# A change to a kernel

A Trainium2 kernel in raw Bass. Each change is traced through the code before it is run; then its result is given, and at the end why.

## The inputs

From the reference program:

~~~python
D_MODEL = 1024
BATCH = 1
SEQ = 512
DEPTH = 1
CHUNK = 64
HEAD_DIM = 64
N_Q_HEADS = 16
N_KV_HEADS = 2
Q_GROUP = N_Q_HEADS // N_KV_HEADS
WINDOW = 128
N_PREV_CHUNKS = WINDOW // CHUNK - 1
ROPE_THETA = 10000.0
D_ATTN_Q = N_Q_HEADS * HEAD_DIM
D_ATTN_KV = N_KV_HEADS * HEAD_DIM
D_RNN = 1280
N_RNN_BLOCKS = 16
RNN_BLOCK = D_RNN // N_RNN_BLOCKS
CONV_WIDTH = 4
RG_C = 8.0
D_IN = D_ATTN_Q + 2 * D_ATTN_KV + 2 * D_RNN
N_EXPERTS = 32
TOP_K = 4
D_EXPERT = 1024
SWIGLU_LIMIT = 7.0
SWIGLU_ALPHA = 1.702
MOE_BLOCK = 128
NORM_EPS = 1e-6
N_MOD = 6
kernel_name = "hybrid_swa_rglru_moe_block"
~~~

The reference program's inputs, by name, type and shape:

~~~text
x: float32 [1, 512, 1024]
c: float32 [1, 1024]
positions: int32 [1, 512]
w_ada: float32 [1, 1024, 6144]
b_ada: float32 [1, 6144]
g_pre_mix: float32 [1, 1024]
g_post_mix: float32 [1, 1024]
g_pre_ffn: float32 [1, 1024]
g_post_ffn: float32 [1, 1024]
w_in: float32 [1, 1024, 3840]
sinks: float32 [1, 16]
conv_w: float32 [1, 4, 1280]
conv_b: float32 [1, 1280]
w_rg_a: float32 [1, 16, 80, 80]
b_rg_a: float32 [1, 16, 80]
w_rg_x: float32 [1, 16, 80, 80]
b_rg_x: float32 [1, 16, 80]
rg_lambda: float32 [1, 1280]
w_branch_attn: float32 [1, 1024, 1024]
w_branch_rnn: float32 [1, 1280, 1024]
w_merge_gate: float32 [1, 1024, 2048]
b_merge_gate: float32 [1, 2048]
w_out: float32 [1, 1024, 1024]
w_router: float32 [1, 1024, 32]
b_router: float32 [1, 32]
w_e1: float32 [1, 32, 1024, 2048]
b_e1: float32 [1, 32, 2048]
w_e2: float32 [1, 32, 1024, 1024]
b_e2: float32 [1, 32, 1024]
~~~

## The kernel

This version passes the check below. Parts that the changes do not touch are left out, as marked.

~~~python
from contextlib import ExitStack
import concourse.bass as bass
from concourse import mybir
ALU = mybir.AluOpType
ACT = mybir.ActivationFunctionType
F32 = mybir.dt.float32
F32R = mybir.dt.float32r
BF16 = mybir.dt.bfloat16
I32 = mybir.dt.int32
U32 = mybir.dt.uint32
AX_X = mybir.AxisListType.X
P = 128
KB = 1024
SEQ, D = 512, 1024
KT = D // P
TT = SEQ // P
CHUNK, HD, NQ, NKV = 64, 64, 16, 2
NC = SEQ // CHUNK
D_RNN, RB, NRB = 1280, 80, 16
MT = D_RNN // P
CONV = 4
NE, TOPK, DE = 32, 4, 1024
LIMIT, ALPHA = 7.0, 1.702
SIG_LIMIT = 0.9999933068838914
# ... lines 25 to 27 left out
N_FIRST = NE - 1
N_LAST = N_BLOCKS - N_FIRST
# ... lines 30 to 35 left out
MS = 12
HS = 4
R_CONVW, R_BMG, R_GPM, R_C, R_CONVB, R_BA, R_BX, R_LAM, R_END = 0, 40, 56, 64, 72, 82, 92, 102, 112
# ... lines 39 to 41 left out
PAIRS = [(k, m) for m in range(MT) for k in gate_pairs(m)]
READY = [[m for m in range(MT) if max(gate_pairs(m)) // 2 == j] for j in range(MT // 2)]
HALF_PAIRS = len(PAIRS) // 2
def gate_pieces():
    out = []
    for q, (k, m) in enumerate(PAIRS[:HALF_PAIRS]):
        for b in range(NRB // 2):
            r0, r1 = max(b * RB, k * P), min((b + 1) * RB, (k + 1) * P)
            c0, c1 = max(b * RB, m * P), min((b + 1) * RB, (m + 1) * P)
# ... lines 51 to 76 left out
WEIGHTS = [n for n, it in enumerate(STREAM) if it[0] != "ada"]
ADAS = [n for n, it in enumerate(STREAM) if it[0] == "ada"]
W_MIX = len(WEIGHTS)
W_RNN, W_BR, W_KV, W_Q, W_MG, W_BA, W_OUT = 0, 10, 22, 23, 27, 31, 35
assert W_OUT + 4 == W_MIX and (W_MIX + 1) % HS == 0
BR_GATE = [WEIGHTS.index(STREAM.index(("mg", D + W * p))) for p in range(4)]
BR_PROJ = [WEIGHTS.index(STREAM.index(("br", p, 0))) for p in range(4)]
# ... lines 84 to 89 left out
class Steps:
    def __init__(self, eng, sem):
        self.eng, self.sem, self.n, self.at = eng, sem, 0, None
    def __call__(self, ins):
        ins.then_inc(self.sem, 1)
        self.n += 1
        return ins
    def wait(self, back=0):
        n = self.n - back
        self.eng.wait_ge(self.sem, n if self.at is None else self.at + n)
    def link(self, ins):
        self(ins)
        self.wait()
def hybrid_block(nc, a, out):
    with ExitStack() as ctx:
        def sem(name):
            return ctx.enter_context(nc.semaphore(name))
# ... lines 107 to 118 left out
        ident = keep("ident", [P, P])
        ones = keep("ones", [P, P])
        iota_f = keep("iota_f", [P, P])
        before = keep("before", [P, P])
# ... lines 123 to 126 left out
        modc = keep("modc", [P, 2, KT])
        small = keep("small", [P, 64])
# ... lines 129 to 132 left out
        topw = keep("topw", [P, TT, TOPK])
        ssq = keep("ssq", [P, 4, TT])
# ... lines 135 to 145 left out
        def z(name, shape, dt, kb):
            return put(name, shape, dt, zone + int(kb * KB))
# ... lines 148 to 151 left out
        hT = [z(f"hT{i}", [P, KT, SEQ], F32R, 16 * i) for i in range(2)]
# ... lines 153 to 155 left out
        xt = z("xt", [P, TT, D], F32, 88)
        rows = z("rows", [P, P], F32, 104)
        htmp = z("htmp", [P, 2, SEQ], F32, 106)
        xjunk = z("xjunk", [P, D], F32, 110)
        acc = [z("acc0", [P, 2 * D], F32, 114), z("acc1", [P, 2 * D], F32, 114), z("acc2", [P, 2 * D], F32, 92)]
        gw = z("gw", [P, 2, len(PAIRS), P], F32, 88)
# ... lines 162 to 183 left out
        hfT = z("hfT", [P, KT, P], F32, 88)
# ... lines 185 to 188 left out
        wr = z("wr", [P, KT, NE], F32, 114)
        brt = z("brt", [P, NE], F32, 115)
        bt16 = z("bt16", [NE, 3 * DE], BF16, 88)
# ... lines 192 to 194 left out
        pick = z("pick", [P, 2, TOPK * TT], F32, 104.75)
        over_f = z("over_f", [P, N_LAST + 2], F32, 105)
        ohe = z("ohe", [P, 2, TOPK * TT, NE], F32, 118)
        oh_slot = z("oh_slot", [P, TOPK * TT, P], F32, 64)
        oh_blk = z("oh_blk", [P, TOPK * TT, 64], F32, 72)
        tabf = z("tabf", [P, 2, 64], F32, 76)
        route = z("route", [P, 40, NE], F32, 98)
        xg = z("xg", [P, D], F32, 64)
        xT = [z(f"xT{i}", [P, KT, P], F32R, 68 + 4 * i) for i in range(2)]
        sg, gmin, ucl = (z(n, [P, 512], F32, 76 + 2 * i) for i, n in enumerate(("sg", "gmin", "ucl")))
        act_h = z("act_h", [P, 2, 512], F32, 82)
        aT = [z(f"aT{i}", [P, KT, P], F32R, 86 + 4 * i) for i in range(2)]
# ... lines 207 to 216 stand in the diff
        yk_d = nc.dram_tensor("yk_d", (SEQ * TOPK, D), F32).ap()
        chunk_in = [sem(f"chunk_in{i}") for i in range(MS)]
        hi_done = sem("hi_done")
        split_done = sem("split_done")
        chunk_used = sem("chunk_used")
        ada_used = sem("ada_used")
        small_in = sem("small_in")
        rows_in = sem("rows_in")
# ... lines 225 to 228 left out
        gw_zero = sem("gw_zero")
# ... lines 230 to 242 left out
        tr_done = sem("tr_done")
        htmp_done = sem("htmp_done")
        hT_hi = sem("hT_hi")
        hT_done = sem("hT_done")
# ... lines 247 to 299 left out
        x2_out = sem("x2_out")
        h2_tr = sem("h2_tr")
        hfT_done = sem("hfT_done")
        lg_ps = sem("lg_ps")
# ... lines 304 to 312 left out
        tab_done = sem("tab_done")
# ... lines 314 to 319 left out
        glu_step = sem("glu_step")
        sg_done = sem("sg_done")
# ... lines 322 to 324 left out
        aT_done = sem("aT_done")
        y_done = sem("y_done")
        y_out = sem("y_out")
# ... lines 328 to 340 stand in the diff
        x_tok = a["x"][0].rearrange("(i p) d -> p i d", p=P)
        def chunk_src(it):
            if it[0] == "ada":
# ... lines 344 to 350 left out
            if it[0] == "br":
                h = MT // 2
                return w_br[it[2] * h * P:(it[2] + 1) * h * P, it[1] * W:(it[1] + 1) * W].rearrange("(k p) n -> p k n", p=P), h
            return w_out[it[1] * 2 * P:(it[1] + 1) * 2 * P, :].rearrange("(k p) n -> p k n", p=P), 2
        def tile_ready(eng, first, t, w):
            if t % 2 == 0:
                eng.wait_ge(first, t // 2 + 1)
            else:
                eng.wait_ge(chunk_used, w + 1)
# ... lines 360 to 365 left out
        def words(it):
            return (MT // 2) * W if it[0] == "br" else CH
# ... lines 368 to 370 left out
        mix_uses = [len([n for n in range(len(STREAM)) if n % RS == i]) if i < RS else 0 for i in range(MS)]
        def slot_free(eng, n):
            if STREAM[n][0] == "ada":
                eng.wait_ge(ada_used, ADAS.index(n) + 1)
            else:
                eng.wait_ge(chunk_used, WEIGHTS.index(n) + 1)
        def expert_src(e, i):
            if i < 8:
                half, what, kk = i // 4, (i // 2) % 2, i % 2
                c0 = what * DE + half * 512
                return w_e1[0, e, kk * 512:(kk + 1) * 512, c0:c0 + 512].rearrange("o (k p) n -> p (o k) n", p=P)
            r0 = (i - 8) * 256
            return w_e2[0, e, r0:r0 + 256, :].rearrange("o (k p) n -> p (o k) n", p=P)
# ... lines 384 to 390 stand in the diff
                              a[("w_rg_a", "w_rg_x")[which]][0, b::NRB // 2, r0 - b * RB:r1 - b * RB, c0 - b * RB:c1 - b * RB]
                              .rearrange("b p n -> p b n")).then_inc(gw_in, 16)
# ... lines 393 to 398 stand in the diff
                src, k = chunk_src(it)
                dst = raw[n % RS][:, 0:words(it)]
                if k is not None:
                    dst = dst.rearrange("p (k n) -> p k n", k=k)
                sp.dma_start(dst, src).then_inc(chunk_in[n % RS], 16)
                if n == KT + RS - 1:
                    load_gate_weights(sp, 0)
            sp.wait_ge(chunk_used, W_BA)
            for i in list(range(RS, 8)) + list(range(RS)) + list(range(8, MS)):
                if i < RS:
                    slot_free(sp, last_use[i])
# ... lines 410 to 422 stand in the diff
                    e = sp.value_load(over_i[0:1, bass.DynSlice(t, 1)], min_val=0, max_val=NE - 1)
# ... lines 424 to 443 stand in the diff
            g = nc.gpsimd
            g.memset(ident[:, :], 0.0).then_inc(consts, 1)
            g.memset(ones[:, :], 1.0).then_inc(consts, 1)
# ... lines 447 to 453 left out
            g.affine_select(out=ident[:, :], in_=ident[:, :], compare_op=ALU.not_equal, fill=1.0, base=0,
                            pattern=[[-1, P]], channel_multiplier=1).then_inc(consts, 1)
            g.iota(asgv[:, :, :], pattern=[[1, TOPK], [P * TOPK, TT]], base=1, channel_multiplier=TOPK,
# ... lines 457 to 464 stand in the diff
            pool.wait_ge(acc_zero, 2)
            pool.dma_start(acc[1][0:1, :], a["b_ada"][0:1, CH:2 * CH]).then_inc(acc_in[1], 16)
            pool.wait_ge(gates_ps, MT)
# ... lines 468 to 474 left out
            pool.wait_ge(tab_done, 1)
# ... lines 476 to 478 left out
            g.memset(small[:, 60:61], 0.0).then_inc(ysb_free, 1)
            pool.wait_ge(xg_zero, 1)
            def gather(at):
                g.tensor_copy(idx_now[:, 0:1], tok_i[:, at:at + 1]).then_inc(idx_done, 1)
# ... lines 483 to 486 left out
            def scatter_dma():
                pool.indirect_dma_start(out=yk_d[:, :], out_offset=bass.IndirectOffsetOnAxis(
                    ap=idx_now[:, 1:2].bitcast(U32), axis=0), in_=ysb[:, :], in_offset=None,
                                        bounds_check=SEQ * TOPK - 1, oob_is_err=False).then_inc(y_out, 16)
# ... lines 491 to 495 left out
            def iteration(b):
# ... lines 497 to 507 left out
                pool.wait_ge(y_out, b * 16 + 16)
                tick(2).then_inc(ysb_free, 1)
            with pool.Fori(0, N_FIRST) as b:
                iteration(b)
            n_last = pool.value_load(over_i[0:1, N_LAST + 1:N_LAST + 2], min_val=1, max_val=N_LAST)
# ... lines 513 to 519 stand in the diff
            s = nc.scalar
            act.dma_start(rows[R_C:R_C + KT, :], a["c"].rearrange("o (r c) -> (o r) c", c=P)).then_inc(rows_in, 16)
# ... lines 522 to 530 stand in the diff
            sk = a["sinks"].rearrange("o (t h) -> h o t", h=2)
            for h in range(2):
                act.dma_start(sink[64 * h:64 * h + 64, :], sk[h].to_broadcast([64, 8]), allow_slow_non_contiguous=True).then_inc(small_in, 16)
            act.dma_start(freq[:, :], a["inv_freq"][:, :]).then_inc(small_in, 16)
            act.wait_ge(cols_done, 1)
            s.activation(small[:, 0:8], cols[:, R_C:R_C + 8], ACT.Exp, scale=-1.0).then_inc(cexp, 1)
            act.wait_ge(x_in, 16)
            for i in range(TT):
                if i:
                    act.wait_ge(ssq_done, i)
                s.activation(xjunk[:, :], xt[:, i, :], ACT.Square, accum_out=ssq[:, 0, i:i + 1]).then_inc(ssq_done, 1)
# ... lines 542 to 550 stand in the diff
                n = WEIGHTS[w]
                c = words(STREAM[n])
                act.wait_ge(chunk_in[n % RS], 16 * (n // RS + 1))
                if w >= HS:
# ... lines 555 to 560 stand in the diff
            load_gate_weights(act, 1)
            act.wait_ge(sp_done, 1)
            def conv_rows(j):
                for m in (2 * j, 2 * j + 1):
# ... lines 565 to 567 left out
                    s.activation(xrp[:, CONV - 1:CONV - 1 + SEQ], ps[:, m % 2, :], ACT.Copy).then_inc(xrp_done, 1)
            def gelu_square(m):
# ... lines 570 to 572 left out
                s.activation(g2[:, m % 2, :], ps[:, 4 + m % 4, :], ACT.Square).then_inc(g2_done, 1)
# ... lines 574 to 577 left out
            for j in range(MT // 2):
                if 2 * j + 2 < MT:
                    conv_rows(j + 1)
                for m in READY[j]:
# ... lines 582 to 590 left out
                    s.activation(th_a[:, :], dec[:, :], ACT.Square).then_inc(a_done, 1)
# ... lines 592 to 600 left out
                    s.activation(rnnT[0][:, m, :], g2[:, m % 2, :], ACT.Copy).then_inc(rnn_hi, 1)
                    if m == READY[j][-1] and j < MT // 2 - 1 or m == MT - 2:
                        round_hi(2 * j + 5)
            act.wait_ge(rnn_lo, MT)
            act.dma_start(scale_f[:, :], a["g_pre_ffn"].to_broadcast([P, D])).then_inc(gpost_in, 16)
# ... lines 606 to 627 left out
            for g_ in range(NKV):
                for h in range(2):
                    s.activation(kT[64 * h:64 * h + 64, g_, :], rot[64 * g_:64 * g_ + 64, 0, :], ACT.Copy).then_inc(kT_done, 1)
            round_hi(W_Q + 1)
            act.wait_ge(chunk_used, W_KV + 1)
            for twice in range(2):
                for bank, b0, nb in ((1, 0, 4), (2, 4, 3)):
                    s.activation(vb[:, b0:b0 + nb, :, twice, :],
                                 ps[:, bank, 0:nb * P].rearrange("p (b g d) -> p b g d", g=NKV, d=HD), ACT.Copy).then_inc(v_done, 1)
# ... lines 637 to 646 left out
            for step_ in range(NU + 3):
                u = step_
                if u < NU:
# ... lines 650 to 654 left out
                    for jj in range(4):
                        s.activation(prob[:, u % 2, jj, 0:n], ps[:, u % 2, jj * P:jj * P + n], ACT.Exp,
                                     bias=small[:, o + jj:o + jj + 1], scale=HD ** -0.5,
                                     accum_out=small[:, 16 + o + jj:17 + o + jj])
                    s.activation(small[:, 32 + o:36 + o], small[:, 4 + o:8 + o], ACT.Exp).then_inc(e_done, 1)
                u = step_ - 2
                if 0 <= u < NU:
# ... lines 662 to 665 left out
                    s.activation(probT[0:n, u % 2, :, :], ps[0:n, 2 + u % 2, :].rearrange("p (j n) -> p j n", n=P), ACT.Copy).then_inc(pT_done, 1)
                u = step_ - 3
                if u >= 0:
                    g_, c = u // NC, u % NC
                    act.wait_ge(o_ps, u + 1)
                    for h in range(2):
                        s.activation(attn[64 * h:64 * h + 64, 4 * g_:4 * g_ + 4, c, 0, :],
                                     ps[64 * h:64 * h + 64, 4 + u % 2, :].rearrange("p (j h q) -> p j h q", h=2, q=CHUNK)[:, :, h, :],
                                     ACT.Copy).then_inc(o_hi, 1)
# ... lines 675 to 683 left out
            for t in range(KT):
                act.wait_ge(mrg_sum, t + 1)
                s.activation(mrgT[0][:, t, :], mtmp[:, t % 2, :], ACT.Copy, scale=0.5).then_inc(mrg_hi, 1)
# ... lines 687 to 693 left out
            act.dma_start(wr[:, :, :], a["w_router"][0].rearrange("(k p) n -> p k n", p=P)).then_inc(bt_in, 16)
            act.dma_start(brt[:, :], a["b_router"].to_broadcast([P, NE])).then_inc(bt_in, 16)
            act.wait_ge(bpart_done, 1)
            act.wait_ge(chunk_used, W_MIX)
            squares = [0]
            def square_sum(src, dst):
                if squares[0]:
                    act.wait_ge(e_ssq, squares[0])
                s.activation(junk[:, :] if len(src.shape) == 2 else junk[:, :].rearrange("p (b n) -> p b n", b=2),
                             src, ACT.Square, accum_out=dst).then_inc(e_ssq, 1)
                squares[0] += 1
                act.wait_ge(e_ssq, squares[0])
            def post_norm(i):
                square_sum(ps[:, 2 * i:2 * i + 2, :], ssq[:, 0, i:i + 1])
                s.activation(ssq[:, 1, i:i + 1], ssq[:, 0, i:i + 1], ACT.Sqrt, bias=eps[:, 0:1], scale=1.0 / D).then_inc(e_rms, 1)
            def pre_norm(i):
                act.wait_ge(x2_done, i + 1)
                square_sum(x2[:, i, :], ssq[:, 2, i:i + 1])
                s.activation(ssq[:, 3, i:i + 1], ssq[:, 2, i:i + 1], ACT.Sqrt, bias=eps[:, 0:1], scale=1.0 / D).then_inc(n_rms, 1)
            def h2_columns(i):
# ... lines 714 to 716 left out
                if i:
                    act.wait_ge(lg_ps, i)
                s.activation(hfT[:, :, :], ps[:, 2 * i:2 * i + 2, :].rearrange("p b (k n) -> p (b k) n", n=P), ACT.Copy).then_inc(hfT_done, 1)
            post_norm(0)
            post_norm(1)
            for i in range(TT):
# ... lines 723 to 725 left out
                if i == TT - 1:
                    act.dma_start(x2_d.rearrange("(i p) d -> p i d", p=P), x2[:, :, :]).then_inc(x2_out, 16)
# ... lines 728 to 731 left out
            for i in range(TT):
                s.activation(topw[:, i, :], topw[:, i, :], ACT.Exp, accum_out=ssq[:, 0, i:i + 1]).then_inc(wexp, 1)
            def hi_x(b, half):
                act.wait_ge(xT_ps, b * 2 + (half + 1))
                s.activation(xT[0][:, 4 * half:4 * half + 4, :], ps[:, 6 + half, :].rearrange("p (k n) -> p k n", n=P), ACT.Copy).then_inc(xT_hi, 1)
            def hi_w(b, i):
                act.wait_ge(chunk_in[i], b * 16 + 16 * (mix_uses[i] + 1))
                act.wait_ge(chunk_used, b * MS + (W_MIX + i - HS + 1))
                s.activation(hi[i % HS][:, :], raw[i][:, :], ACT.Copy).then_inc(hi_done, 1)
            def sigmoid(b, half):
                act.wait_ge(chunk_used, b * MS + (W_MIX + 4 * half + 2))
                if half:
                    act.wait_ge(glu_done, b * 2 + 1)
                s.activation(sg[:, :], ps[:, 2 * half, :], ACT.Sigmoid, scale=ALPHA).then_inc(sg_done, 1)
            def hi_a(b, half):
                act.wait_ge(aT_ps, b * 2 + (half + 1))
                s.activation(aT[0][:, 4 * half:4 * half + 4, :], ps[:, 6 + half, :].rearrange("p (k n) -> p k n", n=P), ACT.Copy).then_inc(aT_hi, 1)
            def iteration(b, more):
                for i in range(3, MS):
# ... lines 751 to 759 stand in the diff
                hi_x(b + 1, 1)
                def next_three():
                    for i in range(3):
# ... lines 763 to 765 left out
                act.wait_ge(chunk_used, b * MS + (W_MIX + MS))
                s.activation(ysb[:, :].rearrange("p (h n) -> p h n", h=2), ps[:, 4:6, :], ACT.Copy).then_inc(y_done, 1)
            s.activation(small[:, 61:62], eps[:, :], ACT.Copy).then_inc(y_done, 1)
# ... lines 769 to 772 left out
            with act.Fori(0, N_FIRST) as b:
                iteration(b, lambda f: f())
            n_last = act.value_load(over_i[0:1, N_LAST + 1:N_LAST + 2], min_val=1, max_val=N_LAST)
            with act.Fori(0, N_LAST) as t:
                with act.If(n_last > t):
                    def if_more(f):
                        with act.If(n_last > t + 1):
                            f()
# ... lines 781 to 787 stand in the diff
        def _(dve):
            v = nc.vector
            step = Steps(dve, dve_step)
# ... lines 791 to 794 left out
            def advance(w):
                while w < W_MIX and done_items[0] <= WEIGHTS[w]:
                    n = done_items[0]
                    done_items[0] += 1
                    it, r = STREAM[n], raw[n % RS]
                    if it[0] == "ada":
                        q = ADAS.index(n)
                        part, k = it[1], it[2]
                        dve.wait_ge(chunk_in[n % RS], 16 * (n // RS + 1))
                        if k == 0:
                            dve.wait_ge(acc_in[part], 16)
                        else:
                            dve.wait_ge(ada_used, q)
                        v.scalar_tensor_tensor(out=acc[part][:, :], in0=r[:, :], scalar=scol[:, k:k + 1],
                                               in1=acc[part][:, :], op0=ALU.mult, op1=ALU.add).then_inc(ada_used, 1)
                    else:
                        ww = WEIGHTS.index(n)
                        c = words(it)
                        dve.wait_ge(hi_done, ww + 1)
                        v.tensor_tensor(lo[n % RS][:, 0:c], r[:, 0:c], hi[hi_slot(ww)][:, 0:c].bitcast(F32),
                                        ALU.subtract).then_inc(split_done, 1)
# ... lines 816 to 821 left out
            v.tensor_tensor(scol[:, :], cols[:, R_C:R_C + 8], small[:, 0:8], ALU.mult).then_inc(scol_done, 1)
            link(v.tensor_scalar(small[:, 30:40], cols[:, R_LAM:R_LAM + MT], -1.0, None, ALU.mult))
            v.tensor_tensor(small[:, 10:20], small[:, 30:40], cols[:, R_LAM:R_LAM + MT], ALU.max).then_inc(sp_exp, 1)
            link(v.tensor_scalar(small[:, 30:40], small[:, 30:40], 0.0, None, ALU.max))
            v.tensor_scalar(bcol[:, 0:16], cols[:, R_BMG:R_BMG + 16], 0.5, None, ALU.mult)
            v.tensor_scalar(bcol[:, 16:26], cols[:, R_BA:R_BA + MT], 0.5, None, ALU.mult)
            link(v.tensor_scalar(bcol[:, 26:36], cols[:, R_BX:R_BX + MT], 0.5, None, ALU.mult))
            dve.wait_ge(scol_done, 1)
            while STREAM[done_items[0]][0] == "ada":
# ... lines 831 to 833 left out
                if k == KT // 2:
                    dve.wait_ge(rms_done, 1)
                    link(v.reciprocal(ssq[:, 1, :], ssq[:, 1, :]))
                    for i in range(TT):
                        v.tensor_scalar(xt[:, i, :], xt[:, i, :], ssq[:, 1, i:i + 1], None, ALU.mult).then_inc(xn_done, 1)
                dve.wait_ge(chunk_in[n % RS], 16 * (n // RS + 1))
                if k == 0:
                    dve.wait_ge(acc_in[0], 16)
                else:
# ... lines 843 to 848 stand in the diff
            v.tensor_tensor(modc[:, 1, :], modc[:, 1, :], cols[:, R_GPM:R_GPM + KT], ALU.mult).then_inc(mod_done, 1)
            dve.wait_ge(mod_done, 1)
            for k in range(KT + 1):
                if k < KT:
                    dve.wait_ge(tr_done, k + 1)
# ... lines 854 to 860 stand in the diff
                    dve.wait_ge(hT_hi, k)
                    ins = v.tensor_tensor(hT[1][:, k - 1, :], htmp[:, (k - 1) % 2, :], hT[0][:, k - 1, :].bitcast(F32), ALU.subtract)
# ... lines 863 to 869 stand in the diff
                for t in range(1, CONV):
                    ins = v.scalar_tensor_tensor(out=x_, in0=xrp[:, t:t + SEQ], scalar=w_[t], in1=x_, op0=ALU.mult, op1=ALU.add)
                    if t < CONV - 1:
                        link(ins)
                ins.then_inc(conv_done, 1)
            advance(1)
            dve.wait_ge(cexp, 2)
            e_, z_, z2_, p_ = small[:, 20:30], small[:, 40:50], small[:, 50:60], small[:, 10:20]
# ... lines 878 to 928 left out
            for q in range(8):
                dve.wait_ge(mod_ps, 2 + q)
                h = slice(512 * (q % 2), 512 * (q % 2) + 512)
                if q < 2:
                    ins = v.tensor_tensor(gate_m[:, h], gate_m[:, h], ps[:, q, :], ALU.mult)
                elif q < 4:
                    ins = v.tensor_copy(shift_f[:, h], ps[:, q, :])
                elif q < 6:
                    ins = v.scalar_tensor_tensor(out=scale_f[:, h], in0=ps[:, q, :], scalar=1.0, in1=scale_f[:, h], op0=ALU.add, op1=ALU.mult)
                else:
                    ins = v.tensor_tensor(gate_f[:, h], gate_f[:, h], ps[:, q, :], ALU.mult)
                ins.then_inc(mod_done, 1)
# ... lines 941 to 960 left out
            for h in range(2):
                ins = v.tensor_scalar(sin[64 * h:64 * h + 32, :], sin[64 * h:64 * h + 32, :], -1.0, None, ALU.mult)
# ... lines 963 to 971 left out
            def rotate_q(t):
# ... lines 973 to 982 left out
                for h in range(2):
                    hs = slice(64 * h, 64 * h + 64)
                    ins = v.tensor_tensor(qbd[hs, t, :, h, :], rot[hs, r, :].rearrange("p (c q) -> p c q", q=CHUNK),
# ... lines 986 to 991 left out
            for step_ in range(NU + 3):
# ... lines 993 to 1020 left out
                if u >= 0:
                    g_, c = u // NC, u % NC
                    dve.wait_ge(o_hi, 2 * u + 2)
                    for h in range(2):
                        hs = slice(64 * h, 64 * h + 64)
                        ins = v.tensor_tensor(attn[hs, 4 * g_:4 * g_ + 4, c, 1, :],
# ... lines 1027 to 1058 left out
            v.tensor_copy(sel[:, :], onehot[:, 0:1].to_broadcast([3 * NE, P])).then_inc(sel_done, 1)
            v.memset(over_f[:, :], float(NE - 1)).then_inc(bpart_done, 1)
# ... lines 1061 to 1082 left out
            def choose(i):
                dve.wait_ge(lg_ps, i + 1)
# ... lines 1085 to 1097 left out
            for k in range(TOPK):
                for i in range(TT):
                    ins = v.tensor_scalar(oh[:, TT * k + i, :], iota_e, idxf[:, i, k:k + 1], None, ALU.is_equal)
# ... lines 1101 to 1104 left out
            for i in range(TT):
                ins = v.tensor_scalar(topw[:, i, :], top8[:, i, 0:TOPK], top8[:, i, 0:1], None, ALU.subtract)
            ins.then_inc(wsub, 1)
# ... lines 1108 to 1123 left out
            for t, val in ((0, blk), (1, q0)):
                for k in range(TOPK):
                    ins = v.tensor_tensor(prod[:, TT * k:TT * k + TT, :], oh[:, TT * k:TT * k + TT, :], val, ALU.mult)
                link(ins)
                link(v.tensor_reduce(pick[:, t, :], prod, AX_X, ALU.add))
            dve.wait_ge(x2_out, 16)
# ... lines 1130 to 1133 left out
            for o in range(N_OVER):
                ins = v.tensor_scalar(route[:, 24 + o, :], incl, float(o), None, ALU.is_le)
# ... lines 1136 to 1142 left out
            link(v.tensor_tensor(topw[:, :, :], topw[:, :, :], ssq[:, 0, :].unsqueeze(2).to_broadcast([P, TT, TOPK]), ALU.mult))
# ... lines 1144 to 1148 left out
            v.tensor_scalar(tok_i[:, :], asg_i[:, :], 2, None, ALU.arith_shift_right).then_inc(tab_done, 1)
            def lo_w(b, i):
                dve.wait_ge(hi_done, b * MS + (W_MIX + i + 1))
# ... lines 1152 to 1155 left out
                v.tensor_tensor(xT[1][:, h, :], ps[:, 6 + half, :].rearrange("p (k n) -> p k n", n=P),
                                xT[0][:, h, :].bitcast(F32), ALU.subtract).then_inc(xT_done, 1)
            def lo_a(b, half):
                dve.wait_ge(aT_hi, b * 2 + (half + 1))
# ... lines 1160 to 1187 stand in the diff
                lo_x(b + 1, 1)
                def next_three():
                    for i in range(3):
# ... lines 1191 to 1196 left out
            with dve.Fori(0, N_FIRST) as b:
                iteration(b, lambda: b + 1, lambda f: f())
            n_last = dve.value_load(over_i[0:1, N_LAST + 1:N_LAST + 2], min_val=1, max_val=N_LAST)
            with dve.Fori(0, N_LAST) as t:
                with dve.If(n_last > t):
                    def if_more(f):
                        with dve.If(n_last > t + 1):
# ... lines 1204 to 1224 stand in the diff
            PARTS = ((0, 0), (0, 1), (1, 0))
            def chunk(w):
                pe.wait_ge(split_done, w + 1)
# ... lines 1228 to 1235 stand in the diff
                                  start=start and k == 0 and q == 0, stop=stop and k == kn - 1 and q == 2)
                return last
            pe.wait_ge(consts, 7)
            pe.wait_ge(rows_in, 16 * 8)
            nc.tensor.transpose(ps[:, 7, 0:R_END], rows[0:R_END, :], ident[0:R_END, 0:R_END]).then_inc(cols_ps, 1)
            pe.wait_ge(xn_done, TT)
            for k in range(KT):
# ... lines 1243 to 1262 stand in the diff
                for m in (2 * j, 2 * j + 1):
                    if m >= 4:
                        pe.wait_ge(gelu_done, m - 3)
                    last = feature_major(4 + m % 4, parts, (m % 2) * P, hT, 0, KT, True, True)
                    last.then_inc(chunk_used if m % 2 else g_ps, 1)
            def branch_gate(p):
                parts = chunk(BR_GATE[p])
                for t in (2 * p, 2 * p + 1):
                    if p == 0:
                        pe.wait_ge(xrp_done, MT)
# ... lines 1273 to 1276 left out
                    feature_major(gate_bank(t), parts, (t % 2) * P, hT, 0, KT, True, True).then_inc(chunk_used if t % 2 else bg_ps, 1)
# ... lines 1278 to 1297 left out
            def sums_over_partitions(acc_, bank0):
                for q in range(4):
                    mm(ps[:, bank0 + q, :], ones[:, :], acc_[:, q * 512:(q + 1) * 512], start=True, stop=True).then_inc(mod_ps, 1)
            pe.wait_ge(gates_read, 2 * MT)
            pe.wait_ge(gelu_done, MT)
            pe.wait_ge(rnn_lo, MT)
            for p in range(4):
                for half in range(2):
                    parts = chunk(BR_PROJ[p] + half)
                    for t in (2 * p, 2 * p + 1):
# ... lines 1308 to 1310 left out
                        if t % 2 or half:
                            last.then_inc(chunk_used if t % 2 else bp_ps, 1)
# ... lines 1313 to 1320 left out
            parts = chunk(W_KV)
            pe.wait_ge(mod_done, 5)
            feature_major(0, parts, 0, hT, 0, KT, True, True).then_inc(kv_ps, 1)
            for b in range(NC - 1):
                bank, c0 = 1 + b // 4, (b % 4) * P
# ... lines 1326 to 1330 left out
            last.then_inc(chunk_used, 1)
            def q_tile(t):
                parts = chunk(W_Q + t // 2)
# ... lines 1334 to 1337 left out
                feature_major(q_bank(t), parts, (t % 2) * P, hT, 0, KT, True, True).then_inc(chunk_used if t % 2 else q_ps, 1)
            def merge_gate(t):
                parts = chunk(W_MG + t // 2)
# ... lines 1341 to 1344 left out
                feature_major(6 + t % 2, parts, (t % 2) * P, hT, 0, KT, True, True).then_inc(chunk_used if t % 2 else ag_ps, 1)
            for t in range(4):
                q_tile(t)
            for step_ in range(NU + 3):
                u = step_
                if u < NU:
                    g_, c = u // NC, u % NC
                    k0, n = (0, CHUNK) if c == 0 else (CHUNK * (c - 1), 2 * CHUNK)
# ... lines 1353 to 1387 left out
            for t in range(KT):
                parts = chunk(W_BA + t // 2)
                if t >= 4:
                    pe.wait_ge(mrg_sum, t - 3)
                for k in range(KT):
                    for q, (xa, wa) in enumerate(PARTS):
                        wk = parts[wa].rearrange("p (k n) -> p k n", k=KT)
                        last = mm(ps[:, t % 4, :].rearrange("p (c q) -> p c q", q=CHUNK), wk[:, k, (t % 2) * P:(t % 2) * P + P],
                                  attn[:, k, :, xa, :], start=k == 0 and q == 0, stop=k == KT - 1 and q == 2)
                last.then_inc(chunk_used if t % 2 else ap_ps, 1)
            for q in range(4):
                parts = chunk(W_OUT + q)
# ... lines 1400 to 1402 left out
                for i in range(TT):
                    for h in range(2):
                        for kk in range(2):
                            for s_, (xa, wa) in enumerate(PARTS):
                                wk = parts[wa].rearrange("p (k n) -> p k n", k=2)
                                last = mm(ps[:, 2 * i + h, :], mrgT[xa][:, 2 * q + kk, i * P:(i + 1) * P], wk[:, kk, h * 512:(h + 1) * 512],
# ... lines 1409 to 1423 stand in the diff
                for j in range(i + 1):
                    mm(ps[:, 0, i * NE:(i + 1) * NE], before[:, :] if j == i else ones[:, :], mask[:, j, :], start=j == 0, stop=j == i)
            for i in range(TT):
                last = mm(ps[:, 1, 0:NE], ones[:, :], mask[:, i, :], start=i == 0, stop=i == TT - 1)
            last.then_inc(rank_ps, 1)
            for q in range(TOPK * TT):
                pe.wait_ge(oh_done, q + 1)
                last = mm(ps[:, 2, 0:N_BLOCKS + 1], oh_slot[:, q, :], oh_blk[:, q, 0:N_BLOCKS + 1], start=q == 0, stop=q == TOPK * TT - 1)
            last.then_inc(tab_ps, 1)
            def turn_x(half):
                for k in range(4):
                    last = nc.tensor.transpose(ps[:, 6 + half, k * P:(k + 1) * P], xg[:, (4 * half + k) * P:(4 * half + k + 1) * P], ident[:, :])
                last.then_inc(xT_ps, 1)
            def turn_a(half):
                for k in range(4):
                    last = nc.tensor.transpose(ps[:, 6 + half, k * P:(k + 1) * P], act_h[:, half, k * P:(k + 1) * P], ident[:, :])
                last.then_inc(aT_ps, 1)
            def bias(bank, c0):
                mm(ps[:, bank, :], sel[:, :], bpart[:, c0:c0 + 512], start=True, stop=False)
            def expert_parts(i, kn):
                return [t[:, :].rearrange("p (k n) -> p k n", k=kn) for t in (hi[i % HS], lo[i])]
            def iteration(b):
                for i in range(8):
                    half, what, kk = i // 4, (i // 2) % 2, i % 2
                    bank = 2 * half + what
# ... lines 1449 to 1451 left out
                    pe.wait_ge(split_done, b * MS + (W_MIX + i + 1))
                    if kk == 0:
                        bias(bank, what * DE + half * 512)
                    wk = expert_parts(i, 4)
                    for k in range(4):
# ... lines 1457 to 1463 stand in the diff
                    if i == 8:
                        pe.wait_ge(y_done, b + 1)
                        pe.wait_ge(aT_done, b * 2 + 1)
# ... lines 1467 to 1471 left out
                    pe.wait_ge(split_done, b * MS + (W_MIX + i + 1))
# ... lines 1473 to 1481 left out
                    last.then_inc(chunk_used, 1)
# ... lines 1483 to 1491 left out
            n_last = pe.value_load(over_i[0:1, N_LAST + 1:N_LAST + 2], min_val=1, max_val=N_LAST)
# ... lines 1493 to 1507 left out
    half = HD // 2
# ... lines 1509 to 1517 left out
~~~

## The check

Each version is built for the chip and then run in the instruction-level simulator with its race detector on. The run must end, and the outputs must be finite and agree with the reference within bounds. A version can fail by a data race, a semaphore race, a deadlock, NaN or inf, wrong values, a read of memory that it has not written, or a refusal by the build. The simulator fills memory that was never written with NaN and refuses most reads of bytes that still belong to an earlier tile.

## Change 1, to the kernel above

~~~diff
--- before.py
+++ after.py
@@ -207,10 +207,10 @@
         ysb = z("ysb", [P, D], F32, 94)
         sel = z("sel", [3 * NE, P], BF16, 116)
         onehot = z("onehot", [3 * NE, NE], BF16, 117)
-        yk = z("yk", [P, 2, TOPK, D], F32, 0)
-        x2t = z("x2t", [P, 2, D], F32, 32)
-        comb = z("comb", [P, 2, D], F32, 40)
-        tjunk = z("tjunk", [P, D], F32, 48)
+        yk = z("yk", [P, TT, TOPK, D], F32, 0)
+        comb = z("comb", [P, TT, D], F32, 64)
+        tjunk = z("tjunk", [P, D], F32, 80)
+        x2t = [z(f"x2t{i}", [P, 2, D], F32, (98, 118)[i]) for i in range(2)]
         ps = ctx.enter_context(nc.psum_tensor("ps", [P, 8, 512], F32))
         h2_d = nc.dram_tensor("h2_d", (SEQ, D), F32).ap()
         x2_d = nc.dram_tensor("x2_d", (SEQ, D), F32).ap()
@@ -328,13 +328,13 @@
         ysb_free = sem("ysb_free")
         gpost_in = sem("gpost_in")
         idx_done = sem("idx_done")
-        moe_done = sem("moe_done")
-        yk_in = [sem(f"yk_in{i}") for i in range(2)]
+        yk_in = [sem(f"yk_in{i}") for i in range(TT)]
+        x2t_in = sem("x2t_in")
         comb_done = sem("comb_done")
         t_ssq = sem("t_ssq")
         t_rms = sem("t_rms")
         fin_done = sem("fin_done")
-        out_done = [sem(f"out_done{i}") for i in range(2)]
+        out_done = sem("out_done")
         tail_step = sem("tail_step")
         w_in, w_mg, w_ba, w_br, w_out = (a[n][0] for n in ("w_in", "w_merge_gate", "w_branch_attn", "w_branch_rnn", "w_out"))
         w_e1, w_e2 = a["w_e1"], a["w_e2"]
@@ -384,7 +384,7 @@
         def expert_dst(i):
             return raw[i][:, :].rearrange("p (k n) -> p k n", k=4 if i < 8 else 2)
         def load_gate_weights(eng, which):
-            eng.wait_ge(gw_zero, 1)
+            eng.wait_ge(gw_zero, which + 1)
             for q, b, r0, r1, c0, c1 in GATE_PIECES:
                 k, m = PAIRS[q]
                 eng.dma_start(gw[r0 - k * P:r1 - k * P, which, q::HALF_PAIRS, c0 - m * P:c1 - m * P],
@@ -393,6 +393,9 @@
         block = ctx.enter_context(nc.Block())
         @block.sync
         def _(sp):
+            sp.dma_start(rows[R_CONVW:R_CONVW + CONV * MT, :], a["conv_w"][0].rearrange("j (r c) -> (j r) c", c=P)).then_inc(rows_in, 16)
+            for r0, name in ((R_BA, "b_rg_a"), (R_BX, "b_rg_x")):
+                sp.dma_start(rows[r0:r0 + MT, :], a[name][0].rearrange("b j -> (b j)").rearrange("(r c) -> r c", c=P)).then_inc(rows_in, 16)
             for n, it in enumerate(STREAM):
                 if n >= RS:
                     slot_free(sp, n - RS)
@@ -410,13 +413,16 @@
                 elif i == 8:
                     sp.wait_ge(chunk_used, W_MIX)
                 sp.dma_start(expert_dst(i), expert_src(bass.DynSlice(0, 1), i)).then_inc(chunk_in[i], 16)
+            sp.wait_ge(tab_done, 1)
+            sp.wait_ge(x2_out, 16)
+            for i in range(2):
+                sp.dma_start(x2t[i][:, :, :], x2_d[i * 2 * P:(i + 1) * 2 * P, :].rearrange("(i p) d -> p i d", p=P)).then_inc(x2t_in, 16)
             def load_expert(e, b):
                 for i in range(MS):
                     sp.wait_ge(chunk_used, b * MS + (W_MIX - MS + i + 1))
                     sp.dma_start(expert_dst(i), expert_src(bass.DynSlice(e, 1), i)).then_inc(chunk_in[i], 16)
             with sp.Fori(1, N_FIRST) as b:
                 load_expert(b, b)
-            sp.wait_ge(tab_done, 1)
             n_last = sp.value_load(over_i[0:1, N_LAST + 1:N_LAST + 2], min_val=1, max_val=N_LAST)
             with sp.Fori(0, N_LAST) as t:
                 with sp.If(n_last > t):
@@ -424,20 +430,13 @@
                     load_expert(e, t + N_FIRST)
             yk_rows = yk_d.rearrange("(i p k) d -> i p k d", p=P, k=TOPK)
             out_tok = out[0].rearrange("(i p) d -> i p d", p=P)
-            x2_tok = x2_d.rearrange("(i p) d -> i p d", p=P)
-            sp.wait_ge(moe_done, 1)
-            sp.wait_ge(x2_out, 16)
-            for i in range(2):
+            sp.wait_ge(y_out, n_last * 16 + 16 * N_FIRST)
+            for i in range(TT):
                 sp.dma_start(yk[:, i, :, :], yk_rows[i]).then_inc(yk_in[i], 16)
-                sp.dma_start(x2t[:, i, :], x2_tok[i]).then_inc(yk_in[i], 16)
             for i in range(TT):
                 sp.wait_ge(fin_done, i + 1)
-                sp.dma_start(out_tok[i], comb[:, i % 2, :]).then_inc(out_done[i % 2], 16)
-                if i + 2 < TT:
-                    sp.dma_start(yk[:, i % 2, :, :], yk_rows[i + 2]).then_inc(yk_in[i % 2], 16)
-                    sp.dma_start(x2t[:, i % 2, :], x2_tok[i + 2]).then_inc(yk_in[i % 2], 16)
-            for i in range(2):
-                sp.wait_ge(out_done[i], 16 * (TT // 2))
+                sp.dma_start(out_tok[i], comb[:, i, :]).then_inc(out_done, 16)
+            sp.wait_ge(out_done, 16 * TT)
         @block.gpsimd
         def _(pool):
             step = Steps(pool, pool_step)
@@ -457,8 +456,10 @@
                    allow_small_or_imprecise_dtypes=True).then_inc(consts, 1)
             g.affine_select(out=before[:, :], in_=ones[:, :], compare_op=ALU.is_gt, fill=0.0, base=0,
                             pattern=[[1, P]], channel_multiplier=-1).then_inc(consts, 1)
+            pool.wait_ge(tr_done, KT)
+            g.memset(gw[:, 0, :, :], 0.0).then_inc(gw_zero, 1)
             pool.wait_ge(hT_done, KT)
-            g.memset(gw[:, :, :, :], 0.0).then_inc(gw_zero, 1)
+            g.memset(gw[:, 1, :, :], 0.0).then_inc(gw_zero, 1)
             g.memset(xrp[:, 0:CONV - 1], 0.0).then_inc(gw_zero, 1)
             pool.wait_ge(mod_done, 1)
             g.memset(acc[1][:, :], 0.0).then_inc(acc_zero, 1)
@@ -513,7 +514,6 @@
             with pool.Fori(0, N_LAST) as t:
                 with pool.If(n_last > t):
                     iteration(t + N_FIRST)
-            g.memset(small[:, 60:61], 0.0).then_inc(moe_done, 1)
         @block.scalar
         def _(act):
             step = Steps(act, act_step)
@@ -522,9 +522,6 @@
             for r0, name, sz in ((R_BMG, "b_merge_gate", 16), (R_GPM, "g_pre_mix", 8),
                                  (R_CONVB, "conv_b", MT), (R_LAM, "rg_lambda", MT)):
                 act.dma_start(rows[r0:r0 + sz, :], a[name].rearrange("o (r c) -> (o r) c", c=P)).then_inc(rows_in, 16)
-            act.dma_start(rows[R_CONVW:R_CONVW + CONV * MT, :], a["conv_w"][0].rearrange("j (r c) -> (j r) c", c=P)).then_inc(rows_in, 16)
-            for r0, name in ((R_BA, "b_rg_a"), (R_BX, "b_rg_x")):
-                act.dma_start(rows[r0:r0 + MT, :], a[name][0].rearrange("b j -> (b j)").rearrange("(r c) -> r c", c=P)).then_inc(rows_in, 16)
             act.dma_start(xt[:, :, :], x_tok).then_inc(x_in, 16)
             act.dma_start(gate_m[:, :], a["g_post_mix"].to_broadcast([P, D])).then_inc(gpost_in, 16)
             act.dma_start(gate_f[:, :], a["g_post_ffn"].to_broadcast([P, D])).then_inc(gpost_in, 16)
@@ -542,9 +539,6 @@
             act.wait_ge(ssq_done, TT)
             act.wait_ge(consts, 4)
             s.activation(ssq[:, 1, :], ssq[:, 0, :], ACT.Sqrt, bias=eps[:, 0:1], scale=1.0 / D).then_inc(rms_done, 1)
-            for k in range(KT):
-                act.wait_ge(htmp_done, k + 1)
-                s.activation(hT[0][:, k, :], htmp[:, k % 2, :], ACT.Copy).then_inc(hT_hi, 1)
             def round_hi(w):
                 if w >= W_MIX:
                     return
@@ -555,6 +549,9 @@
                     act.wait_ge(chunk_used, w - HS + 1)
                 s.activation(hi[hi_slot(w)][:, 0:c], raw[n % RS][:, 0:c], ACT.Copy).then_inc(hi_done, 1)
             round_hi(0)
+            for k in range(KT):
+                act.wait_ge(htmp_done, k + 1)
+                s.activation(hT[0][:, k, :], htmp[:, k % 2, :], ACT.Copy).then_inc(hT_hi, 1)
             round_hi(1)
             act.wait_ge(sp_exp, 1)
             s.activation(small[:, 20:30], small[:, 10:20], ACT.Exp, scale=-1.0).then_inc(cexp, 1)
@@ -751,9 +748,8 @@
                     hi_w(b, i)
                     if i == 5:
                         sigmoid(b, 0)
-                    if i == 8:
+                    if i == 9:
                         hi_a(b, 0)
-                    if i == 9:
                         sigmoid(b, 1)
                 hi_a(b, 1)
                 hi_x(b + 1, 0)
@@ -781,7 +777,7 @@
                     iteration(t + N_FIRST, if_more)
             for i in range(TT):
                 act.wait_ge(comb_done, i + 1)
-                s.activation(tjunk[:, :], comb[:, i % 2, :], ACT.Square, accum_out=ssq[:, 0, i:i + 1]).then_inc(t_ssq, 1)
+                s.activation(tjunk[:, :], comb[:, i, :], ACT.Square, accum_out=ssq[:, 0, i:i + 1]).then_inc(t_ssq, 1)
                 act.wait_ge(t_ssq, 2 * i + 1)
                 s.activation(ssq[:, 1, i:i + 1], ssq[:, 0, i:i + 1], ACT.Sqrt, bias=eps[:, 0:1], scale=1.0 / D).then_inc(t_ssq, 1)
         @block.vector
@@ -843,6 +839,7 @@
                     dve.wait_ge(ada_used, k)
                 v.scalar_tensor_tensor(out=acc[0][:, :], in0=raw[n % RS][:, :], scalar=scol[:, k:k + 1],
                                        in1=acc[0][:, :], op0=ALU.mult, op1=ALU.add).then_inc(ada_used, 1)
+            advance(0)
             dve.wait_ge(mod_ps, 1)
             link(v.tensor_copy(modc[:, 0, :], ps[:, 6, 0:KT]))
             link(v.tensor_scalar(modc[:, 1, :], ps[:, 6, KT:2 * KT], 1.0, None, ALU.add))
@@ -854,7 +851,7 @@
                     if k >= 2:
                         dve.wait_ge(hT_hi, k - 1)
                         dve.wait_ge(hT_done, k - 1)
-                    v.tensor_scalar(htmp[:, k % 2, :], ps[:, k % 4, :], modc[:, 1, k:k + 1], modc[:, 0, k:k + 1],
+                    v.tensor_scalar(htmp[:, k % 2, :], ps[:, 2 + k % 4, :], modc[:, 1, k:k + 1], modc[:, 0, k:k + 1],
                                     ALU.mult, ALU.add).then_inc(htmp_done, 1)
                 if k:
                     dve.wait_ge(htmp_done, k)
@@ -863,7 +860,7 @@
                     ins.then_inc(hT_done, 1)
             def conv(m):
                 if m == 0:
-                    dve.wait_ge(gw_zero, 2)
+                    dve.wait_ge(gw_zero, 3)
                 dve.wait_ge(xrp_done, m + 1)
                 x_, w_ = xc[:, (m + 2) % 6, :], [col(R_CONVW + t * MT + m) for t in range(CONV)]
                 link(v.tensor_scalar(x_, xrp[:, 0:SEQ], w_[0], col(R_CONVB + m), ALU.mult, ALU.add))
@@ -1160,28 +1157,33 @@
                 h = slice(4 * half, 4 * half + 4)
                 v.tensor_tensor(aT[1][:, h, :], ps[:, 6 + half, :].rearrange("p (k n) -> p k n", n=P),
                                 aT[0][:, h, :].bitcast(F32), ALU.subtract).then_inc(aT_done, 1)
-            def glu(b, half, st):
-                dve.wait_ge(chunk_used, b * MS + (W_MIX + 4 * half + 4))
+            def glu_gate(b, half, st):
+                dve.wait_ge(chunk_used, b * MS + (W_MIX + 4 * half + 2))
                 if half:
                     dve.wait_ge(glu_done, b * 2 + 1)
-                v.tensor_scalar(gmin[:, :], ps[:, 2 * half, :], LIMIT, None, ALU.min)
-                st(v.tensor_scalar(ucl[:, :], ps[:, 2 * half + 1, :], LIMIT, -LIMIT, ALU.min, ALU.max))
+                st(v.tensor_scalar(gmin[:, :], ps[:, 2 * half, :], LIMIT, None, ALU.min))
                 st.wait()
                 dve.wait_ge(sg_done, b * 2 + (half + 1))
                 st(v.scalar_tensor_tensor(out=gmin[:, :], in0=sg[:, :], scalar=SIG_LIMIT, in1=gmin[:, :], op0=ALU.min, op1=ALU.mult))
+            def glu_up(b, half, st):
+                dve.wait_ge(chunk_used, b * MS + (W_MIX + 4 * half + 4))
+                st(v.tensor_scalar(ucl[:, :], ps[:, 2 * half + 1, :], LIMIT, -LIMIT, ALU.min, ALU.max))
                 st.wait()
                 v.scalar_tensor_tensor(out=act_h[:, half, :], in0=ucl[:, :], scalar=1.0, in1=gmin[:, :], op0=ALU.add, op1=ALU.mult).then_inc(glu_done, 1)
             st = Steps(dve, glu_step)
             def iteration(b, next_expert, more):
-                st.n, st.at = 0, b * 4
+                st.n, st.at = 0, b * 6
                 for i in range(3, MS):
                     lo_w(b, i)
+                    if i == 5:
+                        glu_gate(b, 0, st)
+                    if i == 7:
+                        glu_up(b, 0, st)
+                    if i == 9:
+                        lo_a(b, 0)
+                        glu_gate(b, 1, st)
                     if i == 10:
-                        glu(b, 1, st)
-                    if i == 6:
-                        glu(b, 0, st)
-                    if i == 8:
-                        lo_a(b, 0)
+                        glu_up(b, 1, st)
                 lo_a(b, 1)
                 lo_x(b + 1, 0)
                 v.tensor_copy(sel[:, :], onehot[:, bass.DynSlice(next_expert(), 1)].to_broadcast([3 * NE, P])).then_inc(sel_done, 1)
@@ -1204,21 +1206,27 @@
                             f()
                     iteration(t + N_FIRST, lambda: dve.value_load(over_i[0:1, bass.DynSlice(t + 1, 1)], min_val=0, max_val=NE - 1), if_more)
             tl = Steps(dve, tail_step)
-            for i in range(TT):
-                c_ = comb[:, i % 2, :]
-                dve.wait_ge(yk_in[i % 2], 32 * (i // 2 + 1))
-                if i >= 2:
-                    dve.wait_ge(out_done[i % 2], 16 * (i // 2))
-                tl.link(v.tensor_scalar(c_, yk[:, i % 2, 0, :], topw[:, i, 0:1], None, ALU.mult))
+            def combine(i):
+                c_ = comb[:, i, :]
+                dve.wait_ge(yk_in[i], 16)
+                tl.link(v.tensor_scalar(c_, yk[:, i, 0, :], topw[:, i, 0:1], None, ALU.mult))
                 for k in range(1, TOPK):
-                    ins = v.scalar_tensor_tensor(out=c_, in0=yk[:, i % 2, k, :], scalar=topw[:, i, k:k + 1], in1=c_, op0=ALU.mult, op1=ALU.add)
+                    ins = v.scalar_tensor_tensor(out=c_, in0=yk[:, i, k, :], scalar=topw[:, i, k:k + 1], in1=c_, op0=ALU.mult, op1=ALU.add)
                     if k < TOPK - 1:
                         tl.link(ins)
                 ins.then_inc(comb_done, 1)
+            def finish(i):
+                c_ = comb[:, i, :]
                 dve.wait_ge(t_ssq, 2 * i + 2)
                 tl.link(v.reciprocal(ssq[:, 1, i:i + 1], ssq[:, 1, i:i + 1]))
                 tl.link(v.scalar_tensor_tensor(out=c_, in0=c_, scalar=ssq[:, 1, i:i + 1], in1=gate_f[:, :], op0=ALU.mult, op1=ALU.mult))
-                v.tensor_tensor(c_, c_, x2t[:, i % 2, :], ALU.add).then_inc(fin_done, 1)
+                v.tensor_tensor(c_, c_, x2t[i // 2][:, i % 2, :], ALU.add).then_inc(fin_done, 1)
+            combine(0)
+            dve.wait_ge(x2t_in, 32)
+            for i in range(TT):
+                if i + 1 < TT:
+                    combine(i + 1)
+                finish(i)
         @block.tensor
         def _(pe):
             mm = nc.tensor.matmul
@@ -1228,8 +1236,10 @@
                 n = WEIGHTS[w]
                 c = words(STREAM[n])
                 return hi[hi_slot(w)][:, 0:c], lo[n % RS][:, 0:c]
-            def feature_major(bank, parts, c0, acts, k0, kn, start, stop):
+            def feature_major(bank, parts, c0, acts, k0, kn, start, stop, ready=None):
                 for k in range(kn):
+                    if ready is not None:
+                        pe.wait_ge(ready, k + 1)
                     for q, (xa, wa) in enumerate(PARTS):
                         wk = parts[wa].rearrange("p (k n) -> p k n", k=kn)
                         last = mm(ps[:, bank, :], wk[:, k, c0:c0 + P], acts[xa][:, k0 + k, :],
@@ -1243,20 +1253,19 @@
                 if k >= 4:
                     pe.wait_ge(htmp_done, k - 3)
                 for i in range(TT):
-                    last = nc.tensor.transpose(ps[:, k % 4, i * P:(i + 1) * P], xt[:, i, k * P:(k + 1) * P], ident[:, :])
+                    last = nc.tensor.transpose(ps[:, 2 + k % 4, i * P:(i + 1) * P], xt[:, i, k * P:(k + 1) * P], ident[:, :])
                 last.then_inc(tr_done, 1)
                 if k == 3:
                     pe.wait_ge(ada_used, KT)
                     for c in range(2 * KT):
                         last = mm(ps[:, 6, c:c + 1], acc[0][:, c * P:(c + 1) * P], ones[:, 0:1], start=True, stop=True)
                     last.then_inc(mod_ps, 1)
-            pe.wait_ge(hT_done, KT)
             def x_tiles(j):
                 parts = chunk(W_RNN + 2 * j)
                 for m in (2 * j, 2 * j + 1):
                     if m >= 2:
                         pe.wait_ge(xrp_done, m - 1)
-                    last = feature_major(m % 2, parts, (m % 2) * P, hT, 0, KT, True, True)
+                    last = feature_major(m % 2, parts, (m % 2) * P, hT, 0, KT, True, True, hT_done if m == 0 else None)
                     last.then_inc(chunk_used if m % 2 else x_ps, 1)
             def g_tiles(j):
                 parts = chunk(W_RNN + 2 * j + 1)
@@ -1409,15 +1418,19 @@
                                           start=q == 0 and kk == 0 and s_ == 0, stop=q == 3 and kk == 1 and s_ == 2,
                                           skip_group_check=True)
                 last.then_inc(chunk_used, 1)
+            def logits(i):
+                pe.wait_ge(hfT_done, i + 1)
+                for k in range(KT):
+                    last = mm(ps[:, 2 * i, 0:NE], hfT[:, k, :], wr[:, k, :], start=k == 0, stop=k == KT - 1)
+                last.then_inc(lg_ps, 1)
             for i in range(TT):
                 pe.wait_ge(h2_done, i + 1)
                 for k in range(KT):
                     last = nc.tensor.transpose(ps[:, 2 * i + k // 4, (k % 4) * P:(k % 4 + 1) * P], h2[:, i % 2, k * P:(k + 1) * P], ident[:, :])
                 last.then_inc(h2_tr, 1)
-                pe.wait_ge(hfT_done, i + 1)
-                for k in range(KT):
-                    last = mm(ps[:, 2 * i, 0:NE], hfT[:, k, :], wr[:, k, :], start=k == 0, stop=k == KT - 1)
-                last.then_inc(lg_ps, 1)
+                if i:
+                    logits(i - 1)
+            logits(TT - 1)
             pe.wait_ge(mask_done, 1)
             mask = route[:, 4:8, :]
             for i in range(TT):
@@ -1457,7 +1470,7 @@
                         for q, (xa, wa) in enumerate(PARTS):
                             last = mm(ps[:, bank, :], xT[xa][:, 4 * kk + k, :], wk[wa][:, k, :], start=False, stop=kk == 1 and k == 3 and q == 2)
                     last.then_inc(chunk_used, 1)
-                    if i == 5:
+                    if i == 6:
                         pe.wait_ge(glu_done, b * 2 + 1)
                         turn_a(0)
                 for i in range(8, MS):
~~~

### Trace

1. The diff, hunk by hunk.
- Tail buffers: yk becomes 64 KiB at 0..64, comb 64..80, tjunk 80..84, x2t two 8 KiB tiles at 98..106 and 118..126.
- Semaphores: moe_done goes; yk_in becomes four, x2t_in is new, out_done becomes one.
- load_gate_weights waits gw_zero which+1; three `rows` loads move from ACT to SP.
- SP: tab_done and x2_out waits and x2t loads precede the expert loop; the tail waits y_out.
- Pool: the gw memset is split in two; the moe_done memset goes.
- ACT: round_hi(0) precedes the hT loop; hi_a(b,0) moves to i==9; the tail indexes comb by i.
- DVE: advance(0) is added; htmp reads banks 2..5; conv waits gw_zero 3; glu is split, with 6 steps per block; the tail is split into combine and finish.
- PE: transposes use banks 2..5; feature_major gets `ready`; logits lag one tile; turn_a(0) moves to i==6.

2. rows. ACT keeps R_C and four loads, SP has three: 8 × 16 = 128, which is `pe.wait_ge(rows_in, 16 * 8)`. Only the full sum is waited for, so the split over two queues does not matter.

3. gw memset. There are 13 (k, m) pairs per five tiles, hence 26 in all; each `which` half is 26 × 512 B = 13 KiB, at 88..101 and 101..114. Does the early first half hit xt (88..104) in use? Its readers are ACT's squares and DVE's scaling, both before xn_done, and the PE transposes. `pool.wait_ge(tr_done, KT)` follows all eight. htmp (106..110), rows (104) and xjunk (110..114) lie in the second half, still behind hT_done KT. The counts are gw[0] = 1, gw[1] = 2, xrp = 3; the users wait 1, 2 and 3. Closed.

4. Early round_hi(0) and advance(0). Can this deadlock? The DVE loop `while STREAM[done_items[0]][0] == "ada"` consumes the leading ada items, so the next item is WEIGHTS[0] and advance(0) handles only that. It needs hi_done 1, from ACT, which comes after rms_done; DVE's ada loop needs rms_done, issued earlier on ACT. SP stalls in load_gate_weights only after issuing n = KT+RS-1, and the slot for the first weight after KT ada items is freed by ada_used. With part 0 holding KT items, n = 8 is loaded before the stall. No cycle. The placement of hi and lo is in left-out lines.

5. hT and the first x tile. Transposes k = 0..7 use banks 2,3,4,5,2,3,4,5; k = 4 waits htmp_done 1, whose DVE read is of bank 2. mod uses bank 6 and cols bank 7. The first x tile writes bank 0 while DVE still reads 2..5, so no bank is shared. With ready=hT_done, k = 0 waits 1 and k = 7 waits 8; hT_done k+1 comes from the subtract that itself waited hT_hi k+1, so both hT halves exist. m = 1 and g_tiles follow the wait for 8, so bank 4 is free of htmp reads. Closed.

6. logits order: T0, T1, L0, T2, L1, T3, L2, L3. hfT is single. ACT's h2_columns(i) waits lg_ps i, hence L(i-1), which now follows T(i). h2_columns(i) needs T(i) anyway, so ACT gains no new cycle. DVE's `choose(i)` waits lg_ps i+1, which now also needs h2_done i+2. If choose(i) were issued before h2(i+1) was made, this would deadlock. Its call sites are left out; that it is a helper named apart suits a deferred call. Banks: L(i-1) writes 2(i-1), T(i) writes 2i and 2i+1; disjoint. This remains an open risk.

7. Expert loop, offsets from W_MIX within a block. ACT hi_w(i) needs chunk i-4 used.
- i=5: sigmoid(0) and glu_gate(0) need 2 chunks used; PE has split 3 and 4 available. Fine.
- PE after chunk 6 waits glu_done 2b+1. That comes from glu_up(0) at DVE i=7, needing 4 chunks and lo_w(7), which needs hi_w(7), which needs 4 used. Fine.
- i=9: hi_w(9) needs 6. hi_a(0) needs turn_a(0), after chunk 6. glu_gate(1) needs 6 used and sg_done 2b+2, and sigmoid(1) follows hi_a(0) with no DVE dependence beyond glu_done 2b+1. Fine.
- i=10: glu_up(1) needs 8 used; chunk 7 needs split 8, already done, and PE is past turn_a(0). Fine.
- PE chunk 8 waits aT_done 2b+1, from lo_a(0) at i=9. Fine.

8. glu hazards. Steps: min 1, multiply 2, ucl 3; half 1 gives 4, 5, 6; at = b*6 matches. glu_up waits 3, which covers the earlier multiply that wrote gmin, the VectorE queue being strict FIFO. sg is rewritten only after glu_done 2b+1, as is gmin. Could ACT's sigmoid and DVE's min read bank 0 together? Both wait chunk_used +2 and nothing orders them. The Trainium skill counts read with read in one bank and quadrant as a collision on hardware. In the old lines too, gmin was read before the sg_done wait, so the pair was already unordered in a version that passed a race detector; the reads return the same data either way. What changes is likelihood of overlap, so a checker keyed to actual timing remains a residual risk.

9. SP and x2t. tab_done is awaited before blocks 1 onward load; block 0's twelve loads are already issued and tab_done needs none of the later ones. x2_d is complete at x2_out 16. x2t[0] covers route (98..103), pick and over_f; x2t[1] covers ohe (118..122). Their printed uses precede the last DVE instruction carrying tab_done, and PE's mask reads precede tab_ps. ysb ends at 98, sel and onehot lie at 116 and 117. Where bpart and h2 lie is left out. Token tile i is x2t[i//2][:, i%2], matching the source rows.

10. Tail. Scatters add 16 per block, N_FIRST + n_last blocks; SP's `n_last * 16 + 16 * N_FIRST` is that exact total, so removing moe_done loses nothing. The last scatter follows y_done, which follows the last block's matmuls, so the expert weights are no longer read when yk lands. comb[0] covers xg: the extra gather for b+1 is read by turn_x, and DVE's lo_x(b+1,1) waits through xT_hi on xT_ps for both halves, before combine in DVE order. comb[1] and comb[2] cover xT: ACT's hi_x writes are ordered by the same wait, and DVE's own lo_x by the intervening tl.link waits. comb[3] covers sg and gmin, long read. tjunk covers ucl and act_h[0], last read before y_done. Closed.

11. combine/finish, i = 0: yk_in[0] 16, four products, comb_done 1; ACT adds t_ssq 2; finish(0) waits 2. At i = 3, finish waits 8 and nothing is combined after it. x2t_in 32 is the sum of two loads. comb tiles are no longer reused, so the out_done waits on DVE are not needed; SP ends on 64.

12. Weighing. No printed line gives a certain fault. The riskiest new access is comb over xg and xT, closed by lo_x(b+1,1)'s wait on xT_hi. The leading doubts are choose's unseen call sites (deadlock), then unseen tiles under x2t (race) and the concurrent gate-bank reads. The forecast is a pass.

Verdict before the run: it passes the check (chance of passing: 75 in 100).

### Result

The version failed with a data race.

~~~text
PsumBankConflict: PSUM bank conflict (core 0): DVE READ(ps) and the earlier Activation READ(ps) both use PSUM bank 0, partitions 0-31, and nothing orders them: the earlier instruction is Activation instruction #429 and engine DVE is only synchronized with Activation instructions through #428.
Prior Instruction I-1578 : ACT Activation wait:S[chunk_used]>=R[Activation_tmp_1573] out=[dt.float32@sg_161_set:[[512, 128], [1, 512]]] in=[dt.float32@ps_set:[[4096, 128], [1, 512]], 0, 1.702, 0] func=ActivationFunctionType.Sigmoid  update:S[sg_done]++1
Current Instruction I-3195 : DVE TensorScalarPtr wait:S[chunk_used]>=R[DVE_tmp_3192] out=[dt.float32@gmin_162_set:[[512, 128], [1, 512]]] in=[dt.float32@ps_set:[[4096, 128], [1, 512]], 7] op0=AluOpType.min reverse0=False op1=AluOpType.bypass reverse1=False apply_transpose=False is_tensor_scalar_addr=False is_scalar_tensor_tensor=False is_tensor_tensor_scan=False negate_second_output=False  update:S[glu_step]++1
~~~

## Trying a fix

Step 8 names this pair: Activation I-1578 (#429) is sigmoid(b, 0), DVE I-3195 is glu_gate's min, both reading bank 0; DVE is synchronized only through #428. Waiting on sg_done before the min supplies the missing order, for bank 2 in half 1 too.

~~~diff
--- before.py
+++ after.py
@@ -1162,7 +1162,7 @@
                 if half:
                     dve.wait_ge(glu_done, b * 2 + 1)
+                dve.wait_ge(sg_done, b * 2 + (half + 1))
                 st(v.tensor_scalar(gmin[:, :], ps[:, 2 * half, :], LIMIT, None, ALU.min))
                 st.wait()
-                dve.wait_ge(sg_done, b * 2 + (half + 1))
                 st(v.scalar_tensor_tensor(out=gmin[:, :], in0=sg[:, :], scalar=SIG_LIMIT, in1=gmin[:, :], op0=ALU.min, op1=ALU.mult))
             def glu_up(b, half, st):
~~~

sg_done is raised by the sigmoid itself, so its bank read ends before the min starts, in both halves. The six glu_step counts stay. No cycle arises: sigmoid(0) needs only chunks, and sigmoid(1) needs glu_done 2b+1 from the earlier glu_up(0) and hi_a(0), whose turn_a(0) precedes DVE's need. What remains is a later fault that this one hid, most likely in the tail buffers or under x2t. Chance of passing: 84 in 100.

The patched version passed the check.

The pass confirms that `sg_done` before the min orders the two gate-bank reads. Half 1 has the same line, but no run tested it alone. The patch cures the fault, though it was not run on a chip. It gives up only the min's freedom to run beside the Sigmoid, which was the fault, and keeps the rest of the change. The tail, where the forecast placed the remaining risk, raised no fault.

## Why change 1 failed

The deciding rule is in the Trainium skill's PSUM page: two engines on one bank and quadrant need an order, reads included. Before the change `glu(b, 0, st)` followed `lo_w(b, 6)`, whose `hi_done` wait reached past `sigmoid(b, 0)`; `lo_w(b, 10)` covered half 1. That page measured error 1004 and mostly wrong data for colliding ScalarE and VectorE reads, so a chip would go wrong whenever they overlap (not run).

The trace in hindsight. Step 8 reached the exact pair, then dropped it. It said of the old lines that "the pair was already unordered in a version that passed a race detector". That was never traced: the old order came through the `hi_done` waits in `lo_w`.

Its "the reads return the same data either way" contradicts the page it cited. Leaving a risk for a checker "keyed to actual timing" was also wrong: the message speaks of synchronization known through an instruction number. Its "What changes is likelihood of overlap" is false too, since the change removed the order itself, and so is step 12's "No printed line gives a certain fault": the deciding waits and call sites are all printed.

Step 7 tested the move from 6 to 5 for deadlock only. Step 12's other doubts, `choose` and the tiles under `x2t`, stand unchanged in the patched version and did not fail there.

To carry over. When a PSUM read or write moves in an engine's program, recount which incidental waits (here `hi_done` through `lo_w`) ordered it against the other engine's access to that bank. Two reads by ScalarE and VectorE need an order too when they touch the same bank and quadrant.
